# A change to a kernel

A Trainium2 kernel in Tile for eight cores. Each change is traced through the code before it is run; then its result is given, and at the end why.

## The inputs

From the reference program:

~~~python
D_MODEL = 1024
BATCH = 1
SEQ = 256
DEPTH = 2
GRID_W = 64
HEAD_DIM = 64
BRANCH_WIDTH = 512
N_BRANCHES = 4
FOURIER_GROUPS = 8
FOURIER_GROUP_DIM = BRANCH_WIDTH // FOURIER_GROUPS
GQA_Q_HEADS = 8
GQA_KV_HEADS = 2
MLSTM_HEADS = 4
MLSTM_HEAD_DIM = BRANCH_WIDTH // MLSTM_HEADS
MLSTM_CHUNK = 128
DIFF_HEADS = 4
DIFF_QK_DIM = 64
DIFF_V_DIM = 2 * DIFF_QK_DIM
REL_BUCKETS = 32
REL_MAX_DIST = 128
Q_BLOCK = 128
D_FF = 2816
CONV_W = 3
ROPE_BASE = 10000.0
EPS = 1e-6
A_W = BRANCH_WIDTH
B_Q_W = GQA_Q_HEADS * HEAD_DIM
B_KV_W = GQA_KV_HEADS * HEAD_DIM
C_W = BRANCH_WIDTH
C_GATE_W = 4 * MLSTM_HEADS
D_QK_W = DIFF_HEADS * 2 * DIFF_QK_DIM
D_V_W = DIFF_HEADS * DIFF_V_DIM
GATE_W = N_BRANCHES * D_MODEL
SPLIT_WIDTHS = (A_W, B_Q_W, B_KV_W, B_KV_W, C_W, C_W, C_W, C_W, C_GATE_W, D_QK_W, D_QK_W, D_V_W, GATE_W)
IN_WIDTH = A_W + B_Q_W + 2 * B_KV_W + 4 * C_W + C_GATE_W + 2 * D_QK_W + D_V_W + GATE_W
kernel_name = 'hybrid_fourier_gqa_mlstm_diffattn_encoder'
def setup_float32(seed: int = 0) -> dict:
    key = jax.random.key(0)
    ks = jax.random.split(key, 17)
    nrm = lambda k, shape: jax.random.normal(k, shape, F32)
    gate_base = jnp.array([0.0, 3.0, 0.0, 3.0], F32)[None, :, None]
    return {
        'x': nrm(ks[0], (BATCH, SEQ, D_MODEL)),
        'norm_mix_g': 1.0 + 0.02 * nrm(ks[1], (DEPTH, D_MODEL)),
        'w_in': nrm(ks[2], (DEPTH, D_MODEL, IN_WIDTH)) * D_MODEL ** -0.5,
        'mlstm_gate_bias': gate_base + 0.1 * nrm(ks[3], (DEPTH, 4, MLSTM_HEADS)),
        'qk_norm_g': 1.0 + 0.02 * nrm(ks[4], (DEPTH, 2, HEAD_DIM)),
        'mlstm_norm_g': 1.0 + 0.02 * nrm(ks[5], (DEPTH, BRANCH_WIDTH)),
        'diff_lambda': 0.1 * nrm(ks[6], (DEPTH, 4, DIFF_QK_DIM)),
        'diff_norm_g': 1.0 + 0.02 * nrm(ks[7], (DEPTH, DIFF_V_DIM)),
        'rel_bias': 0.5 * nrm(ks[8], (REL_BUCKETS, DIFF_HEADS)),
        'w_branch': nrm(ks[9], (DEPTH, N_BRANCHES, BRANCH_WIDTH, D_MODEL)) * BRANCH_WIDTH ** -0.5,
        'w_out': nrm(ks[10], (DEPTH, D_MODEL, D_MODEL)) * D_MODEL ** -0.5,
        'norm_ffn_g': 1.0 + 0.02 * nrm(ks[11], (DEPTH, D_MODEL)),
        'w_up': nrm(ks[12], (DEPTH, D_MODEL, 2 * D_FF)) * D_MODEL ** -0.5,
        'conv_w': nrm(ks[13], (DEPTH, CONV_W, D_FF)) * CONV_W ** -0.5,
        'conv_b': 0.02 * nrm(ks[14], (DEPTH, D_FF)),
        'w_down': nrm(ks[15], (DEPTH, D_FF, D_MODEL)) * D_FF ** -0.5,
        'final_norm_g': 1.0 + 0.02 * nrm(ks[16], (D_MODEL,)),
    }
def setup_float32(seed=0):
    import zlib
    import numpy as np
    out = dict(_drawn_inputs(seed))
    spreads = {}
    factors = {'qk_norm_g': 8.0,
     'mlstm_norm_g': 6.618,
     'diff_norm_g': 4.496,
     'norm_ffn_g': 2.754,
     'conv_b': 3.888,
     'final_norm_g': 2.871}
    for name, (base, spread) in spreads.items():
        noise = np.random.default_rng([zlib.crc32(name.encode()), seed]).standard_normal(out[name].shape)
        drawn = base * np.exp(spread * noise) if base else spread * noise
        out[name] = __import__('jax').numpy.asarray(drawn.astype(out[name].dtype))
    for name, factor in factors.items():
        out[name] = (out[name] * factor).astype(out[name].dtype)
    return out
def setup_inputs():
    return {k: jnp.asarray(v).astype(jnp.bfloat16) for k, v in setup_float32(0).items()}
~~~

## The kernel

This version passes the check below. Parts that the changes do not touch are left out, as marked.

~~~python
import math
import ml_dtypes
import numpy as np
import concourse.bass as bass
from concourse import mybir
BF = mybir.dt.bfloat16
F32 = mybir.dt.float32
HF = mybir.dt.float16
AF = mybir.ActivationFunctionType
ALU = mybir.AluOpType
AX = mybir.AxisListType
GROUPS = [list(range(8))]
EPS = 1e-6
NB16 = ml_dtypes.bfloat16
LOG=[]
def input_shard_spec():
    eight = ("core_a", "core_b", "hbm")
    return {
        "w_branch": (None, None, None, eight),
        "w_out": (None, None, eight),
        "w_down": (None, eight, None),
        "conv_w": (None, None, eight),
        "conv_b": (None, eight),
    }
def _rel_bucket(rel):
    half, max_exact = 16, 8
    n = np.abs(rel)
    nf = np.maximum(n, 1).astype(np.float32)
    large = max_exact + (
        np.log(nf / np.float32(max_exact)).astype(np.float32)
        / np.float32(math.log(128 / max_exact)) * np.float32(half - max_exact)
    ).astype(np.int32)
    large = np.minimum(large, half - 1)
    return np.where(rel > 0, half, 0) + np.where(n < max_exact, n, large)
ORDER = (
# ... lines 36 to 38 left out
def _tables():
# ... lines 40 to 51 left out
    for c in range(2):
# ... lines 53 to 66 left out
        for u, (off, sc) in enumerate([(c * 128, 0.125), (c * 128, 0.125), (0, 1.0), (128, 1.0)]):
            rope[:, u, 0] = tc_[off:off + 128] * sc
            rope[:, u, 1] = ts_[off:off + 128] * sc
    hot = np.zeros((2, 32, 384), np.float32)
    for c in range(2):
        j = np.arange(384)
        hot[c, _rel_bucket(j - 127 - 128 * c), j] = 1.0
    return dict(eye=np.concatenate([e, e[::-1]], 1).astype(NB16), kb=kb.astype(NB16), kh=kh, hot=hot.astype(NB16))
def kernel(tc, ins, outs):
    nc = tc.nc
    V, S, T, P, D = nc.vector, nc.scalar, nc.tensor, nc.gpsimd, nc.sync
    tabs = {k: nc.inline_tensor(v, name="t_" + k) for k, v in _tables().items()}
    out = outs[0]
    ET = mybir.EngineType
    with (
        tc.sbuf_pool(name="cst", bufs=1) as cp,
        tc.sbuf_pool(name="wts", bufs=1) as wp,
        tc.sbuf_pool(name="act", bufs=1) as ap,
        tc.sbuf_pool(name="tmp", bufs=1) as tp,
        tc.tile_pool(name="dr", bufs=1, space=bass.MemoryType.DRAM) as dp,
        tc.psum_pool(name="psJ", bufs=4) as pj,
        tc.psum_pool(name="psC", bufs=2) as pc,
        tc.psum_pool(name="psD", bufs=1) as pd,
        tc.psum_pool(name="psB", bufs=1) as pb,
    ):
        def cload(shape, dt, name, src, eng):
            t = cp.tile(shape, dt, name=name)
            eng.dma_start(out=t[:], in_=src)
            return t
        X = cp.tile([128, 2, 1024], BF, name="X")
# ... lines 97 to 103 left out
        c = pid % 2
        kb = cload([128, 768], BF, "kb", tabs["kb"][bass.ds(c, 1)].rearrange("o p f -> (o p) f"), S)
        ident, J = eye[:, 0:128], eye[:, 128:256]
        MASK = kb[:, 0:512].rearrange("p (k f) -> p k f", k=2)
        gbias = cload([128, 2, 16], BF, "gbias", ins["mlstm_gate_bias"][:, :, :].rearrange("l a b -> l (a b)").partition_broadcast(128), S)
        kf = cp.tile([128, 512], F32, name="kf")
        identf, TU, TL, ONE = (kf[:, i * 128:(i + 1) * 128] for i in range(4))
        mh = cp.tile([128, 4], F32, name="mh")
        P.memset(mh[:], -0.5)
        ones = cp.tile([128, 1], BF, name="ones")
        P.memset(ones[:], 1.0)
        zt = cp.tile([128, 512], BF, name="zt")
        dm = cp.tile([128, 1], F32, name="dm")
        P.memset(dm[:], 0.0)
        AL = [cp.tile([128, 260], BF, name=f"AL{i}") for i in range(3)]
        for i in range(3):
            P.memset(AL[i][:, 0:2], 0.0)
            P.memset(AL[i][:, 258:260], 0.0)
        hot = cload([32, 384], BF, "hot", tabs["hot"][bass.ds(c, 1)].rearrange("o p f -> (o p) f"), P)
        rb = cload([32, 4], BF, "rb", ins["rel_bias"][:, :], P)
        kh = cload([128, 1408], HF, "kh", tabs["kh"][bass.ds(c, 1)].rearrange("o p f -> (o p) f"), P)
        identh, CD, SD = kh[:, 0:128], kh[:, 128:256], kh[:, 256:384]
        rope = kh[:, 896:1408].rearrange("p (u t d) -> p u t d", u=4, t=2)
        CS = kh[:, 384:896].rearrange("p (k f) -> p k f", k=2)
        prx = cp.tile([20, 128], BF, name="prx")
        P.dma_start(out=prx[16:18], in_=ins["mlstm_norm_g"][:, bass.ds(h * 128, 128)])
        P.dma_start(out=prx[18:20], in_=ins["diff_norm_g"][:, :])
        P.dma_start(out=prx[0:16], in_=ins["norm_ffn_g"][:, :].flatten().rearrange("(r p) -> r p", p=128))
        gb = cload([128, 2, 2, 64], BF, "gb", ins["qk_norm_g"][:, :, :].partition_broadcast(128), P)
        lamt = cload([128, 2, 4, 64], BF, "lamt", ins["diff_lambda"][:, :, :].partition_broadcast(128), P)
        crow = cp.tile([8, 352], BF, name="crow")
        P.dma_start(out=crow[0:6], in_=ins["conv_w"][:, :, :].rearrange("l t f -> (l t) f"))
        P.dma_start(out=crow[6:8], in_=ins["conv_b"][:, :])
        gfin = cload([128, 128], BF, "gfin", ins["final_norm_g"][bass.ds(pid * 128, 128)].partition_broadcast(128), P)
        loads, later = [], []
        def issue(dst, src, depth, gate=()):
            i = D.dma_start(out=dst, in_=src)
            for g in gate:
                tc.add_manual_dep(i.ins, g.ins.name,
                                  mybir.DependencyInfo(mybir.DependencyClass.Sync, mybir.DependencyReason.DATA), reason="pace")
            if depth is not None and len(loads) >= depth:
                tc.add_manual_dep(i.ins, loads[-depth].ins.name,
                                  mybir.DependencyInfo(mybir.DependencyClass.Sync, mybir.DependencyReason.DATA), reason="pace")
            loads.append(i)
        def load(dst, src, depth=None):
            if depth == 0:
                later.append((dst, src))
            else:
                issue(dst, src, depth)
        def pump(n, depth, gate=()):
            for k in range(min(n, len(later))):
                issue(*later.pop(0), depth, gate if k == 0 else ())
        W = [dict() for _ in range(2)]
        def wtile(l, name, shape):
            W[l][name] = wp.tile(shape, BF, name="wu" if name == "wu" else f"{name}{l}")
            return W[l][name]
        def load_cols(dst, l, col, n, depth, split):
            win = ins["w_in"][l].rearrange("(k p) n -> p k n", p=128)
            step = 8 // split
            for k in range(0, 8, step):
                load(dst[:, k:k + step], win[:, k:k + step, bass.ds(col, n)] if not isinstance(col, int) else win[:, k:k + step, col:col + n], depth)
        def load_proj(l, depth, split):
            hh = h * 128
# ... lines 167 to 169 left out
            def one(name, off):
                load_cols(wtile(l, name, [128, 8, 128])[:], l, hh + off, 128, depth, split)
# ... lines 172 to 183 left out
        def load_mix(l, depth, split):
            for n in GORD:
                load_cols(wtile(l, f"G{n}", [128, 8, 128])[:], l, pid * 128 + 4880 + n * 1024, 128, depth, split)
            src = ins["w_branch"][l].rearrange("n (k p) m -> p (n k) m", p=128)
            for n in GORD:
                load(wtile(l, f"M{n}", [128, 4, 128])[:], src[:, n * 4:(n + 1) * 4], depth)
        def load_wo(l, depth):
            wo = wtile(l, "wo", [128, 8, 128])
            src = ins["w_out"][l].rearrange("(k p) m -> p k m", p=128)
            for k in range(0, 8, 4):
                load(wo[:, k:k + 4], src[:, k:k + 4], depth)
        def load_ffn(l, depth):
            wu = wtile(l, "wu", [128, 8, 704])
            src = ins["w_up"][l].rearrange("(k p) n -> p k n", p=128)
            for s in range(2):
                for k in range(0, 8, 4):
                    load(wu[:, k:k + 4, s * 352:(s + 1) * 352], src[:, k:k + 4, bass.ds(pid * 352 + s * 2816, 352)], depth)
            wd = wtile(l, "wd", [128, 3, 1024])
            for i in range(2):
                load(wd[:, i], ins["w_down"][l, i * 128:(i + 1) * 128], depth)
            load(wd[0:96, 2], ins["w_down"][l, 256:352], depth)
        FILL = (6, 2, 3, 3, 2, 4)
        GORD, YORD = (2, 0, 3, 1), (2, 0, 3, 1)
# ... lines 207 to 213 left out
        def rsq(out_, in_, n):
            P.tensor_tensor(out=out_, in0=in_, in1=mh[:, 0:n], op=ALU.pow)
        mxg = cp.tile([128, 16], F32, name="mxg")
        prc = cp.tile([128, 20], F32, name="prc")
        ccv = cp.tile([128, 3, 8], F32, name="ccv")
        gown = cp.tile([128, 4], F32, name="gown")
        ghalf = cp.tile([128, 2], F32, name="ghalf")
        ropeg = [cp.tile([128, 4, 2, 64], F32, name=f"ropeg{l}") for l in range(2)]
        lam = cp.tile([128, 2], F32, name="lam")
        gbf = cp.tile([128, 2, 4], F32, name="gbf")
        hog = cp.tile([128, 2], F32, name="hog")
        dgn = cp.tile([128, 2], F32, name="dgn")
        biasF = cp.tile([128, 256], BF, name="biasF")
        dg = [[[cp.tile([128, 128], BF, name=f"dg{l}{t}{i}") for i in range(3)] for t in range(3)] for l in range(2)]
        lam_init = [0.8 - 0.6 * math.exp(-0.3 * l) for l in range(2)]
        st = {}
        def warm(func):
            j = tp.tile([128, 1], F32, name="warm")
            S.activation(out=j[:], in_=dm[:], func=func)
        def keep_warm(n):
            ps = pd.tile([128, 512], F32, name="d")
            for _ in range(n):
                T.matmul(ps[:], zt[:, 0:128], zt[:], start=True, stop=True)
        cur = {}
        def open_exchange(dsts):
            if "ctx" in cur:
                cur["ctx"].__exit__(None, None, None)
            cur["ctx"] = tc.collective(replica_groups=GROUPS, shared_outs=dsts, sems=len(dsts))
            cur["cc"] = cur["ctx"].__enter__()
            cur["free"] = list(cur["cc"].sems)
        def gather(pairs, **how):
            cc = cur["cc"]
            for pay, dst in pairs:
                sem = cur["free"].pop(0)
                inc = cc.remote_dma_broadcast_einops(dst, pay, remote_sem=sem, **(how or dict(repeat="R p f -> S p R f")))
                cc.wait_inc(sem, inc, acquire=[dst])
        def send_x(pss, c1, g1, base, baseg, dst, sall, xname, nm, fill):
            xn = ap.tile([128, 256], F32, name=xname)
            pays, sqs = [], []
            pq = pc.tile([128, 512], F32, name="c")[:, 0:2]
            for j in range(2):
                sl = slice(j * 128, (j + 1) * 128)
                ps = pss(j)
                pay = tp.tile([128, 128], HF, name=f"pay{j}")
                last = V.scalar_tensor_tensor(out=pay[:], in0=ps, scalar=g1, in1=baseg[:, sl], op0=ALU.mult, op1=ALU.add)
                V.scalar_tensor_tensor(out=xn[:, sl], in0=ps, scalar=c1, in1=base[:, sl], op0=ALU.mult, op1=ALU.add)
                sq = tp.tile([128, 128], BF, name=f"sqs{j}")
# ... lines 261 to 268 left out
                sqs.append(sq)
            keep_warm(fill)
            for j in range(2):
                T.matmul(pq[:, j:j + 1], sqs[j][:], ones[:, 0:1], start=True, stop=True)
            sp = tp.tile([128, 2], F32, name="sp")
            V.tensor_copy(out=sp[:], in_=pq)
            gather([(pays[0][:], dst[:, 0]), (pays[1][:], dst[:, 1]), (sp[:], sall[:])])
            return xn
        def rstd_cols(sall, ssq=None):
            if ssq is None:
                ssq = tp.tile([128, 2], F32, name="ssq")
                V.tensor_reduce(out=ssq[:], in_=sall[:].rearrange("p r j -> p j r"), axis=AX.X, op=ALU.add)
            ms = ap.tile([128, 2], F32, name="ms")
            V.tensor_scalar(out=ms[:], in0=ssq[:], scalar1=1.0 / 1024, scalar2=EPS, op0=ALU.mult, op1=ALU.add)
            rc = ap.tile([128, 2], F32, name="rc")
            rsq(rc[:], ms[:], 2)
            return ms, rc
        def rows_mm(rc):
            ps = pc.tile([128, 512], F32, name="c")[:, 0:256]
            for j in range(2):
                T.matmul(ps[:, j * 128:(j + 1) * 128], rc[:, j:j + 1].to_broadcast([128, 128]), identf, start=True, stop=True)
            return ps
        def normed(po, ps_of, nm, post):
            junk = tp.tile([128, 128], F32, name=nm + "jk")
            so = tp.tile([128, 1], F32, name=nm + "so")
            S.activation(out=junk[:], in_=po, func=AF.Square, accum_out=so[:])
            yield
            s2 = tp.tile([128, 1], F32, name=nm + "s2")
            V.tensor_scalar(out=s2[:], in0=so[:], scalar1=1.0 / 128, scalar2=EPS, op0=ALU.mult, op1=ALU.add)
            ro = tp.tile([128, 1], F32, name=nm + "ro")
            rsq(ro[:], s2[:], 1)
            yield
            ob = tp.tile([128, 128], HF, name=nm + "ob")
# ... lines 302 to 308 left out
        def softmax_exp(pss, nm):
            mx = [tp.tile([128, 1], F32, name=f"{nm}mx{i}") for i in range(2)]
            pr = [tp.tile([128, 256], HF, name=f"{nm}p{i}") for i in range(2)]
            sm = tp.tile([128, 2], F32, name=nm + "sm")
            for i in range(2):
                V.tensor_reduce(out=mx[i][:], in_=pss[i], axis=AX.X, op=ALU.max, negate=True)
                yield
                S.activation(out=pr[i][:], in_=pss[i], func=AF.Exp, bias=mx[i][:], accum_out=sm[:, i:i + 1])
                yield
            return pr, sm
        def feat(ps, wt, q):
            u = st["u"]
            uf = u[:].rearrange("p j k t -> p (j k t)")
            for k in range(8):
                r = uf[:, bass.ds(tcc * 1024 + k * 128, 128)] if q is None else u[:, :, k, :] if q == 2 else u[:, q, k, :]
                T.matmul(ps, wt[:, k, :], r, start=(k == 0), stop=(k == 7))
        def toks(ps, wt, j):
            u = st["u"]
            uf = u[:].rearrange("p j k t -> p (j k t)")
            for k in range(8):
                T.matmul(ps, u[:, j, k, :] if j is not None else uf[:, bass.ds(tcc * 1024 + k * 128, 128)], wt[:, k, :], start=(k == 0), stop=(k == 7))
        def pjt():
            return pj.tile([128, 512], F32, name="j")
        def gen_r(l):
            if l == 1:
                st["rc_ms"] = rstd_cols(st["sall"])
            yield
            ps = rows_mm(st["rc_ms"][1])
            yield
            R = ap.tile([128, 256], F32, name="R")
            S.copy(out=R[:], in_=ps)
            st["R"] = R
            yield
            warm(AF.Exp)
            yield
        def gen_c(l):
            w = W[l]
            psg = pc.tile([128, 512], F32, name="c")[:, 0:32].rearrange("p (j g) -> p j g", j=2)
# ... lines 347 to 350 left out
            gs4 = tp.tile([128, 2, 4], F32, name="gs4")
            for j in range(2):
                V.scalar_tensor_tensor(out=gs4[:, j, :].unsqueeze(2), in0=psg[:, j, :].rearrange("p (g h) -> p g h", h=4)[:, :, bass.ds(vh, 1)],
                                       scalar=rc[:, j:j + 1], in1=gbf[:, l, :].unsqueeze(2), op0=ALU.mult, op1=ALU.add)
            yield
            gi = gs4[:].rearrange("p j (d t) -> p t d j", t=2)
            sp = tp.tile([128, 2, 2], F32, name="spl")
            S.activation(out=sp[:], in_=gi[:, 1], func=AF.Softplus, scale=-1.0)
            yield
            pcu = pc.tile([128, 512], F32, name="c")[:, 0:4].rearrange("p (d j) -> p d j", d=2)
            pcf, spf = pcu.rearrange("p d j -> p (d j)"), sp[:].rearrange("p d j -> p (d j)")
            T.matmul(pcf[:, 0:2], TU, spf[:, 0:2], start=True, stop=False)
            T.matmul(pcf[:, 2:4], TL, spf[:, 2:4], start=False, stop=False)
            T.matmul(pcf[:, 1:3], ONE, spf[:, 0:4:3], start=False, stop=True)
            yield
            ac = tp.tile([128, 2, 2], F32, name="ac")
            V.tensor_tensor(out=ac[:], in0=gi[:, 0], in1=pcu, op=ALU.add)
            bq = tp.tile([128, 2], F32, name="bq")
            V.tensor_copy(out=bq[:].unsqueeze(2), in_=pcu[:, :, bass.ds(vc, 1)])
            yield
            psa = pc.tile([128, 512], F32, name="c")[:].rearrange("p (d s) -> p d s", d=2)
            for d in range(2):
                for j in range(2):
                    T.matmul(psa[:, d, j * 128:(j + 1) * 128], ac[:, d, j:j + 1].to_broadcast([128, 128]), identf, start=True, stop=True)
            yield
            am = tp.tile([128, 2, 256], F32, name="am")
            mx_ = tp.tile([128, 2], F32, name="mx_")
            nm = tp.tile([128, 2], F32, name="nm")
# ... lines 379 to 384 left out
            wgt = [tp.tile([128, 256], F32, name=f"wgt{i}") for i in range(2)]
# ... lines 386 to 389 left out
            fl = tp.tile([128, 2], F32, name="fl")
            V.tensor_tensor(out=fl[:], in0=nm[:], in1=bq[:], op=ALU.add)
            yield
            fle = tp.tile([128, 2], F32, name="fle")
            S.activation(out=fle[:], in_=fl[:], func=AF.Exp)
            yield
            pqk = pc.tile([128, 512], F32, name="c")[:, 0:256]
            T.matmul(pqk, st["QO"][:, 0, :], st["KC"][:], start=True, stop=True)
            yield
            tf = tp.tile([128, 2, 256], BF, name="tf")
            den = tp.tile([128, 2], F32, name="den")
# ... lines 401 to 404 left out
            dn = tp.tile([128, 2], F32, name="dn")
# ... lines 406 to 409 left out
            rd = tp.tile([128, 2], F32, name="rd")
            V.reciprocal(out=rd[:], in_=dn[:])
            yield
            dC = tp.tile([128, 2, 128], BF, name="dC")
# ... lines 414 to 416 left out
            pw = pc.tile([128, 512], F32, name="c")[:, 0:256]
# ... lines 418 to 421 left out
            wT = tp.tile([128, 2, 128], BF, name="cwT")
            V.tensor_copy(out=wT[:].rearrange("p a b -> p (a b)"), in_=pw)
            yield
            po = pc.tile([128, 512], F32, name="c")[:, 0:128]
# ... lines 426 to 428 left out
            yield from normed(po, lambda: pc.tile([128, 1024], HF, name="c")[:, 0:128], "c",
                              lambda pt: st["ylast"].append(V.tensor_tensor(out=st["yo"][2][:], in0=pt, in1=st["OG"][:], op=ALU.mult)))
        def gen_q(l):
# ... lines 432 to 436 left out
            KC = tp.tile([128, 256], HF, name="KC")
# ... lines 438 to 445 left out
            QO = tp.tile([128, 2, 128], HF, name="QO")
            V.tensor_tensor(out=QO[:], in0=psq[:, 0:256].rearrange("p (a b) -> p a b", a=2), in1=st["R"][:, bass.ds(vc * 128, 128)].unsqueeze(1).to_broadcast([128, 2, 128]), op=ALU.mult)
            st["QO"] = QO
            yield
        def gen_v(l):
# ... lines 451 to 456 left out
            VC = tp.tile([128, 2, 128], HF, name="VC")
# ... lines 458 to 461 left out
            so_ = tp.tile([128, 128], F32, name="so_")
            S.activation(out=so_[:], in_=st["QO"][:, 1, :], func=AF.Tanh, scale=0.5)
            yield
            OG = tp.tile([128, 128], F32, name="OG")
# ... lines 466 to 468 left out
        def gen_y():
            gather([(st["yo"][n][:], st["Y"][n][:]) for n in YORD])
            yield
        def gen_d(l):
# ... lines 473 to 479 left out
            R = st["R"]
            KD = tp.tile([128, 256], HF, name="KD")
            V.scalar_tensor_tensor(out=KD[:], in0=psk[:, 0:256], scalar=0.125, in1=R[:], op0=ALU.mult, op1=ALU.mult)
            yield
            QD = tp.tile([128, 128], HF, name="QD")
            V.tensor_tensor(out=QD[:], in0=psk[:, 256:384], in1=R[:, bass.ds(vc * 128, 128)], op=ALU.mult)
            yield
            pss = [pd.tile([128, 512], F32, name="d")[:, 0:256], pjt()[:, 0:256]]
            for m in range(2):
                T.matmul(pss[m], J, biasF[:], start=True, stop=False)
                T.matmul(pss[m], QD[m * 64:(m + 1) * 64, :], KD[m * 64:(m + 1) * 64, :], start=False, stop=True)
            yield
            pr, sm = yield from softmax_exp(pss, "d")
            ri = tp.tile([128, 2], F32, name="dri")
            V.reciprocal(out=ri[:], in_=sm[:])
            yield
            dD = tp.tile([128, 2, 128], HF, name="dD")
# ... lines 497 to 499 left out
            pw = pd.tile([128, 512], F32, name="d")[:, 0:256]
# ... lines 501 to 504 left out
            wT = tp.tile([128, 2, 128], HF, name="dwT")
            S.copy(out=wT[:].rearrange("p a b -> p (a b)"), in_=pw)
            yield
            po = pd.tile([128, 512], F32, name="d")[:, 0:128]
# ... lines 509 to 511 left out
            yield from normed(po, lambda: pd.tile([128, 1024], HF, name="d")[:, 0:128], "d",
                              lambda pt: st["ylast"].append(V.tensor_scalar(out=st["yo"][3][:], in0=pt, scalar1=dgn[:, l:l + 1], scalar2=None, op0=ALU.mult)))
        def gen_e(l):
            psv = pjt()[:, 0:256].rearrange("p (a b) -> p a b", a=2)
            for j in range(2):
                toks(psv[:, j, :], W[l]["Dv"][:], j)
                yield
            rc = st["rc_ms"][1]
            VD = tp.tile([128, 2, 128], HF, name="VD")
            st["VD"] = VD
            for j in range(2):
                S.activation(out=VD[:, j, :], in_=psv[:, j, :], func=AF.Copy, scale=rc[:, j:j + 1])
            yield
        def gen_b(l):
            w = W[l]
            ps = pb.tile([128, 512], F32, name="b")
            qk = ps[:, 0:256].rearrange("p (a b) -> p a b", a=4)
            kv = ps[:, 128:384].rearrange("p (t j b) -> p j t b", t=2, j=2)
            for j in range(2):
                toks(kv[:, j], w["Bkv"][:], j)
                yield
            toks(ps[:, 0:128], w["Bq"][:], None)
            yield
            sq = tp.tile([128, 4, 64], F32, name="sq")
            S.activation(out=sq[:], in_=qk, func=AF.Square)
            yield
            ms, rc = st["rc_ms"]
            em = tp.tile([128, 4], F32, name="em")
            V.tensor_scalar(out=em[:, 0:2], in0=ms[:, bass.ds(vc, 1)].to_broadcast([128, 2]), scalar1=EPS, scalar2=None, op0=ALU.mult)
            V.tensor_scalar(out=em[:, 2:4], in0=ms[:], scalar1=EPS, scalar2=None, op0=ALU.mult)
            yield
            rg = ropeg[l]
            ss = tp.tile([128, 4], F32, name="ss")
            V.tensor_reduce(out=ss[:], in_=sq[:], axis=AX.X, op=ALU.add)
            yield
            s2 = tp.tile([128, 4], F32, name="ss2")
            V.scalar_tensor_tensor(out=s2[:], in0=ss[:], scalar=1.0 / 64, in1=em[:], op0=ALU.mult, op1=ALU.add)
            rs = tp.tile([128, 4], F32, name="rs")
            rsq(rs[:], s2[:], 4)
            yield
            ra = tp.tile([128, 4, 64], F32, name="ra")
            V.tensor_tensor(out=ra[:], in0=qk, in1=rg[:, :, 0, :], op=ALU.mult)
            yield
            rb2 = tp.tile([128, 4, 64], F32, name="rb2")
            V.tensor_tensor(out=rb2[:, :, 0:32], in0=qk[:, :, 32:64], in1=rg[:, :, 1, 0:32], op=ALU.mult)
            V.tensor_tensor(out=rb2[:, :, 32:64], in0=qk[:, :, 0:32], in1=rg[:, :, 1, 32:64], op=ALU.mult)
            yield
            VB = tp.tile([128, 2, 64], HF, name="VB")
            for j in range(2):
                S.activation(out=VB[:, j, :], in_=ps[:, 256 + j * 64:320 + j * 64], func=AF.Copy, scale=rc[:, j:j + 1])
            yield
            V.tensor_tensor(out=ra[:], in0=ra[:], in1=rb2[:], op=ALU.add)
            yield
            qkb = tp.tile([128, 4, 64], HF, name="qkb")
            V.tensor_tensor(out=qkb[:], in0=ra[:], in1=rs[:].unsqueeze(2).to_broadcast([128, 4, 64]), op=ALU.mult)
            yield
            pt = pb.tile([64, 1024], HF, name="b")[:, 0:512].rearrange("p (a b) -> p a b", a=4)
            for i in range(4):
                T.transpose(pt[:, i, :], qkb[:, i, :], identh)
            yield
            qkT = tp.tile([64, 4, 128], HF, name="qkT")
            V.tensor_copy(out=qkT[:], in_=pt)
            yield
            pss = [pb.tile([128, 512], F32, name="b")[:, 0:256], pjt()[:, 0:256]]
            for i in range(2):
                T.matmul(pss[i], qkT[:, i, :], qkT[:, 2:4, :], start=True, stop=True)
            yield
            pr, sm = yield from softmax_exp(pss, "b")
            ri = tp.tile([128, 2], F32, name="bri")
            V.reciprocal(out=ri[:], in_=sm[:])
            yield
            dB = tp.tile([128, 2, 128], HF, name="dB")
            for i in range(2):
                V.tensor_scalar(out=dB[:, i, :], in0=identh, scalar1=ri[:, i:i + 1], scalar2=None, op0=ALU.mult)
            yield
            pw = pb.tile([128, 512], F32, name="b")
            for i in range(2):
                for j in range(2):
                    T.matmul(pw[:, (i * 2 + j) * 128:(i * 2 + j + 1) * 128], pr[i][:, j * 128:(j + 1) * 128], dB[:, i, :], start=True, stop=True)
            yield
            pT = tp.tile([128, 4, 128], HF, name="pT")
            S.copy(out=pT[:].rearrange("p a b -> p (a b)"), in_=pw[:])
            yield
            py = pb.tile([128, 512], F32, name="b")[:, 0:128]
            for i in range(2):
                for j in range(2):
                    T.matmul(py[i * 64:(i + 1) * 64, :], VB[:, j, :], pT[:, i * 2 + j, :], start=(j == 0), stop=(j == 1))
            yield
            st["ylast"].append(S.copy(out=st["yo"][1][:], in_=py))
            yield
        def gen_a(l):
            ps = pjt()[:, 0:256].rearrange("p (a b) -> p a b", a=2)
            for j in range(2):
                toks(ps[:, j, :], W[l]["A"][:], j)
                yield
            rc = st["rc_ms"][1]
            A_ = tp.tile([128, 2, 128], HF, name="A_")
            for j in range(2):
                S.activation(out=A_[:, j, :], in_=ps[:, j, :], func=AF.Copy, scale=rc[:, j:j + 1])
            yield
            ps = pjt()[:, 0:256]
            for j in range(2):
                T.matmul(ps, A_[:, j, :], CS[:, j, :], start=(j == 0), stop=(j == 1))
            yield
            p1 = tp.tile([128, 256], HF, name="p1")
            S.copy(out=p1[:], in_=ps)
            yield
            ps = pjt()[:, 0:128]
            T.matmul(ps, CD, p1[:, 0:128], start=True, stop=False)
            T.matmul(ps, SD, p1[:, 128:256], start=False, stop=True)
            yield
            st["ylast"].append(S.copy(out=st["yo"][0][:], in_=ps))
            yield
        def gen_g(l):
            st["th"] = [ap.tile([128, 256], HF, name=f"th{n}") for n in range(4)]
            for n in GORD:
                ps = pjt()[:, 0:256]
                feat(ps, W[l][f"G{n}"][:], 2)
                yield
                gs = tp.tile([128, 256], F32, name="gs", bufs=2)
                V.tensor_tensor(out=gs[:], in0=ps, in1=st["R"][:], op=ALU.mult)
                yield
                S.activation(out=st["th"][n][:], in_=gs[:], func=AF.Tanh, scale=0.5)
                yield
        def gen_f():
            while True:
                keep_warm(1)
                yield
        def gen_x(l):
            xg = tp.tile([128, 256], F32, name="xg")
            V.tensor_scalar(out=xg[:], in0=st["xr"][:], scalar1=gown[:, 2 + l:3 + l], scalar2=None, op0=ALU.mult)
            st["xg"] = xg
            yield
        def gen_m(l):
            acc = None
            for q, n in enumerate(YORD[:3]):
                ps = pjt()[:, 0:256]
                for k in range(4):
                    T.matmul(ps, W[l][f"M{n}"][:, k, :], st["Y"][n][:, 2 * k:2 * k + 2, :], start=(k == 0), stop=(k == 3))
                yield
                pr_ = tp.tile([128, 256], F32, name="gbp", bufs=2)
                V.scalar_tensor_tensor(out=pr_[:], in0=st["th"][n][:], scalar=1.0, in1=ps, op0=ALU.add, op1=ALU.mult)
                yield
                if acc is None:
                    acc = pr_
                else:
                    nacc = tp.tile([128, 256], F32, name="acc", bufs=2)
                    V.tensor_tensor(out=nacc[:], in0=acc[:], in1=pr_[:], op=ALU.add)
                    acc = nacc
                    yield
            n = YORD[3]
            st["mg"] = [tp.tile([128, 128], HF, name=f"mg{j}") for j in range(2)]
            for j in range(2):
                ps = pjt()[:, 0:128]
                for k in range(4):
                    T.matmul(ps, W[l][f"M{n}"][:, k, :], st["Y"][n][:, 2 * k + j, :], start=(k == 0), stop=(k == 3))
                yield
                pr_ = tp.tile([128, 128], F32, name=f"gbl{j}")
                V.scalar_tensor_tensor(out=pr_[:], in0=st["th"][n][:, j * 128:(j + 1) * 128], scalar=1.0, in1=ps, op0=ALU.add, op1=ALU.mult)
                yield
                V.tensor_tensor(out=st["mg"][j][:], in0=acc[:, j * 128:(j + 1) * 128], in1=pr_[:], op=ALU.add)
                yield
        def run(order, **gens):
            g = dict(gens)
            for k in order:
                n0=len(nc.cur_bb.bb.instructions); next(g[k]); ii=list(nc.cur_bb.bb.instructions); LOG.append((order is ORDER[1],k,[(i.name,str(i.engine),type(i).__name__) for i in ii[n0:]]))
        ctx = tc.manual_schedule(engines={ET.PE, ET.Activation, ET.DVE, ET.SP})
        ctx.__enter__()
        V.memset(zt[:], 0.0)
        keep_warm(13)
        vpid = V.partition_id()
        tpid = T.partition_id()
        vc = vpid % 2
        vh = vpid // 2
        tcc = tpid % 2
        ppt = pc.tile([128, 1024], BF, name="c")[:, 0:16]
        T.transpose(ppt, prm[:], ident[0:16, 0:16])
        V.tensor_copy(out=mxg[:], in_=ppt)
        u = ap.tile([128, 2, 8, 128], HF, name="um")
        ssq0 = tp.tile([128, 2], F32, name="ssq0")
        V.memset(ssq0[:], 0.0)
        for j in range(2):
            jk = tp.tile([128, 1024], BF, name="jkx")
            S.activation(out=jk[:], in_=X[:, j], func=AF.Square, accum_out=ssq0[:, j:j + 1])
        for g in range(4):
            pt = pj.tile([128, 1024], BF, name="j")[:, 0:512].rearrange("p (a b) -> p a b", a=2)
            for k in range(2):
                kk = g * 2 + k
                for j in range(2):
                    T.transpose(pt[:, k, j * 128:(j + 1) * 128], X[:, j, kk * 128:(kk + 1) * 128], ident)
                if g < 3:
                    V.tensor_scalar(out=u[:, :, kk, :], in0=pt[:, k].rearrange("p (j t) -> p j t", j=2), scalar1=mxg[:, kk:kk + 1], scalar2=None, op0=ALU.mult)
                else:
                    S.activation(out=u[:, :, kk, :], in_=pt[:, k].rearrange("p (j t) -> p j t", j=2), func=AF.Copy, scale=mxg[:, kk:kk + 1])
            keep_warm(1)
        hb = pd.tile([128, 512], F32, name="d")[0:4, 0:384]
        T.matmul(hb, rb[:], hot[:], start=True, stop=True)
        st["rc_ms"] = rstd_cols(None, ssq0)
        hbs = tp.tile([4, 384], BF, name="hbs")
        V.tensor_copy(out=hbs[:], in_=hb)
        hbd = dp.tile([4, 384], BF, name="hbd")
        P.dma_start(out=hbd[:], in_=hbs[:])
        P.dma_start(out=biasF[:], in_=bass.AP(tensor=hbd[:].tensor, offset=hbd[bass.ds(h, 1)].offset, ap=[[1, 128], [1, 256]]))
        V.tensor_copy(out=kf[:, 0:128], in_=ident)
        V.tensor_copy(out=kf[:, 128:384], in_=kb[:, 512:768])
        V.memset(ONE, 1.0)
        pt = pc.tile([128, 1024], BF, name="c")[:, 0:256]
        for j in range(2):
            T.transpose(pt[:, j * 128:(j + 1) * 128], X[:, j, bass.ds(tpid * 128, 128)], ident)
        xr = ap.tile([128, 256], F32, name="xr0")
        V.tensor_copy(out=xr[:], in_=pt)
        V.tensor_copy(out=gbf[:].unsqueeze(3), in_=gbias[:].rearrange("p l (g h) -> p l g h", h=4)[:, :, :, bass.ds(vh, 1)])
        warm(AF.Softplus)
        def set_rope(l):
            rg = ropeg[l]
            for u0, gi in ((0, 0), (2, 1)):
                V.tensor_tensor(out=rg[:, u0:u0 + 2, 0, :], in0=rope[:, u0:u0 + 2, 0, :],
                                in1=gb[:, l, gi:gi + 1, :].to_broadcast([128, 2, 64]), op=ALU.mult)
                V.tensor_tensor(out=rg[:, u0:u0 + 2, 1, 0:32], in0=rope[:, u0:u0 + 2, 1, 0:32],
                                in1=gb[:, l, gi:gi + 1, 32:64].to_broadcast([128, 2, 32]), op=ALU.mult)
                V.tensor_tensor(out=rg[:, u0:u0 + 2, 1, 32:64], in0=rope[:, u0:u0 + 2, 1, 32:64],
                                in1=gb[:, l, gi:gi + 1, 0:32].to_broadcast([128, 2, 32]), op=ALU.mult)
        def gen_setup():
            set_rope(0)
            yield
            ppt = pd.tile([128, 1024], BF, name="d")[:, 0:20]
            T.transpose(ppt, prx[:], ident[0:20, 0:20])
            yield
            V.tensor_copy(out=prc[:], in_=ppt)
            V.tensor_scalar(out=hog[:], in0=prc[:, 16:18], scalar1=0.5, scalar2=None, op0=ALU.mult)
            for l in range(2):
                V.tensor_scalar(out=dgn[:, l:l + 1], in0=prc[:, 18 + l:19 + l], scalar1=1.0 - lam_init[l], scalar2=None, op0=ALU.mult)
            yield
            lamp = tp.tile([128, 4, 64], F32, name="lamp")
            lv = lamt[:].rearrange("p l (a b) d -> p (l a) b d", b=2)
            V.tensor_tensor(out=lamp[:], in0=lv[:, :, 0, :], in1=lv[:, :, 1, :], op=ALU.mult)
            lams = tp.tile([128, 4], F32, name="lams")
            V.tensor_reduce(out=lams[:], in_=lamp[:], axis=AX.X, op=ALU.add)
            yield
            lame = tp.tile([128, 4], F32, name="lame")
            S.activation(out=lame[:], in_=lams[:], func=AF.Exp)
            yield
            for l in range(2):
                V.scalar_tensor_tensor(out=lam[:, l:l + 1], in0=lame[:, 2 * l + 1:2 * l + 2], scalar=-lam_init[l],
                                       in1=lame[:, 2 * l:2 * l + 1], op0=ALU.add, op1=ALU.subtract)
            yield
            ppt = pd.tile([128, 1024], BF, name="d")[:, 0:24]
            for i in range(3):
                m = 128 if i < 2 else 96
                T.transpose(ppt[0:m, i * 8:(i + 1) * 8], crow[:, i * 128:i * 128 + m], ident[0:8, 0:8])
                V.tensor_copy(out=ccv[0:m, i, :], in_=ppt[0:m, i * 8:(i + 1) * 8])
            for i in range(2):
                V.tensor_copy(out=gown[:, i:i + 1], in_=mxg[:, bass.ds(vpid + i * 8, 1)])
                V.tensor_copy(out=gown[:, 2 + i:3 + i], in_=prc[:, bass.ds(vpid + i * 8, 1)])
            V.tensor_scalar(out=ghalf[:], in0=gown[:, 2:4], scalar1=0.5, scalar2=None, op0=ALU.mult)
            yield
        def set_diag(l):
            for i in range(3):
                m = 128 if i < 2 else 96
                for t in range(3):
                    V.tensor_scalar(out=dg[l][t][i][0:m, 0:m], in0=ident[0:m, 0:m], scalar1=ccv[0:m, i, l * 3 + t:l * 3 + t + 1], scalar2=None, op0=ALU.mult)
        st["xr"] = xr
        for l in range(2):
            w = W[l]
            L = str(l)
            st["u"] = u
            st["ylast"] = []
            st["Y"] = [ap.tile([128, 8, 128], HF, name=f"Y{n}") for n in range(4)]
            MG = [ap.tile([128, 8, 128], HF, name=f"MG{j}") for j in range(2)]
            v = ap.tile([128, 2, 8, 128], HF, name="vf")
            sall = ap.tile([128, 8, 2], F32, name="sallf")
            open_exchange([st["Y"][n][:] for n in YORD] + [MG[0][:], MG[1][:], v[:, 0], v[:, 1], sall[:]])
            st["yo"] = [ap.tile([128, 128], HF, name=f"yo{n}") for n in range(4)]
            gens = dict(r=gen_r(l), c=gen_c(l), q=gen_q(l), v=gen_v(l), d=gen_d(l), e=gen_e(l), b=gen_b(l), a=gen_a(l),
                        g=gen_g(l), x=gen_x(l), m=gen_m(l), y=gen_y())
            if l == 0:
                gens["s"] = gen_setup()
                gens["f"] = gen_f()
            run(ORDER[l], **gens)
            warm(AF.Gelu_apprx_tanh)
            pump(2, 2, st["ylast"])
            pump(2, 1)
            gather([(st["mg"][j][:], MG[j][:]) for j in range(2)])
            set_diag(l)
            if l == 0:
                set_rope(1)
            keep_warm(FILL[0])
            def wo_mm(j):
                ps = pjt()[:, 0:128]
                for k in range(8):
                    T.matmul(ps, w["wo"][:, k, :], MG[j][:, k, :], start=(k == 0), stop=(k == 7))
                return ps
            xr2 = send_x(wo_mm, 0.5, ghalf[:, l:l + 1], st["xr"][:], st["xg"][:], v, sall, "xr2" + L, "f", FILL[1])
            DR = [ap.tile([128, 8, 128], BF, name=f"DR{j}") for j in range(2)]
            if l == 0:
                un = ap.tile([128, 2, 8, 128], HF, name="um")
                st["sall"] = ap.tile([128, 8, 2], F32, name="sallm")
                open_exchange([DR[0][:], DR[1][:], un[:, 0], un[:, 1], st["sall"][:]])
            else:
                FX = [ap.tile([128, 8, 128], BF, name=f"FX{j}") for j in range(2)]
                sallf = [ap.tile([128, 8, 1], F32, name=f"sallF{j}") for j in range(2)]
                open_exchange([DR[0][:], DR[1][:], FX[0][:], sallf[0][:], FX[1][:], sallf[1][:]])
            wu, wd = w["wu"], w["wd"]
            MM = [128, 128, 96]
            hT = ap.tile([128, 3, 256], BF, name="hT")
            _, rc2 = rstd_cols(sall)
            keep_warm(FILL[2])
            def up(ps, s, i, j):
                for k in range(8):
                    r = v[:, :, k, :] if j == 2 else v[:, j, k, :]
                    T.matmul(ps[0:MM[i]], wu[:, k, s * 352 + i * 128:s * 352 + i * 128 + MM[i]], r, start=(k == 0), stop=(k == 7))
                return ps
            pa_ = [pjt()[:, 0:256] for _ in range(3)]
            for j in range(2):
                for i in range(3):
                    up(pa_[i][:, j * 128:(j + 1) * 128], 0, i, j)
                    if j == 1 and i == 0:
                        psr = rows_mm(rc2)
                        R2 = ap.tile([128, 256], F32, name="R")
                        S.copy(out=R2[:], in_=psr)
            for i in range(3):
                V.tensor_tensor(out=AL[i][0:MM[i], 2:258], in0=pa_[i][0:MM[i]], in1=R2[0:MM[i]], op=ALU.mult)
            if l == 0:
                xg2 = tp.tile([128, 256], F32, name="xg")
                V.tensor_scalar(out=xg2[:], in0=xr2[:], scalar1=gown[:, 1:2], scalar2=None, op0=ALU.mult)
            geR, lin = [], []
            def conv(i):
                m = MM[i]
                pcv = pc.tile([128, 512], F32, name="c")[:, 0:256]
                for t in range(3):
                    T.matmul(pcv[0:m], dg[l][t][i][0:m, 0:m], AL[i][0:m, 1 + t:257 + t], start=(t == 0), stop=(t == 2))
                ge = tp.tile([128, 256], F32, name=f"ge{i}")
                S.activation(out=ge[0:m], in_=pcv[0:m], func=AF.Gelu_apprx_tanh, bias=ccv[0:m, i, 6 + l:7 + l])
                gr = tp.tile([128, 256], F32, name=f"gr{i}")
                V.tensor_tensor(out=gr[0:m], in0=ge[0:m], in1=R2[0:m], op=ALU.mult)
                geR.append(gr)
            def hmul(i):
                V.tensor_tensor(out=hT[0:MM[i], i, :], in0=geR[i][0:MM[i]], in1=lin[i][0:MM[i]], op=ALU.mult)
            lin.append(up(pjt()[:, 0:256], 1, 0, 2))
            conv(0)
            lin.append(up(pjt()[:, 0:256], 1, 1, 2))
            hmul(0)
            conv(1)
            lin.append(up(pjt()[:, 0:256], 1, 2, 2))
            hmul(1)
            conv(2)
            hmul(2)
            if l == 0:
                warm(AF.Softplus)
            DP = [ap.tile([128, 8, 128], BF, name=f"DP{j}") for j in range(2)]
            pds = [[pjt()[:].rearrange("p (a b) -> p a b", a=4) for _ in range(2)] for _ in range(2)]
            def down(j, i):
                for g in range(2):
                    for q in range(4):
                        col = (g * 4 + q) * 128
                        T.matmul(pds[j][g][:, q, :], wd[0:MM[i], i, col:col + 128], hT[0:MM[i], i, j * 128:(j + 1) * 128],
                                 start=(i == 0 and q == 0), stop=(i == 2 and q == 3))
            for j in range(2):
                for i in range(3):
                    down(j, i)
                S.copy(out=DP[j][:, 0:4, :], in_=pds[j][0])
                V.tensor_copy(out=DP[j][:, 4:8, :], in_=pds[j][1])
            gather([(DP[j][:], DR[j][:]) for j in range(2)], rearrange="R p S f -> S p R f")
            keep_warm(FILL[3])
            if l == 0:
                def sum_mm(j):
                    ps = pjt()[:, 0:128]
                    for k in range(8):
                        T.matmul(ps, ident, DR[j][:, k, :], start=(k == 0), stop=(k == 7))
                    return ps
                u = un
                st["xr"] = send_x(sum_mm, 1.0, gown[:, 1:2], xr2[:], xg2[:], u, st["sall"], "xr1", "m", FILL[4])
                keep_warm(FILL[5])
            else:
                ctx.__exit__(None, None, None)
                ctx = tc.manual_schedule(engines={ET.PE, ET.Activation, ET.DVE, ET.SP, ET.Pool})
                ctx.__enter__()
                pairs = []
                for j in range(2):
                    ps = pjt()[:, 0:128]
                    T.matmul(ps, xr2[:, j * 128:(j + 1) * 128], identf, start=True, stop=False)
                    for k in range(8):
                        T.matmul(ps, DR[j][:, k, :], ident, start=False, stop=(k == 7))
                    xo = tp.tile([128, 128], BF, name=f"xo{j}")
                    V.tensor_tensor(out=xo[:], in0=ps, in1=gfin[:], op=ALU.mult)
                    sp = tp.tile([128, 1], F32, name=f"spf{j}")
                    jk = tp.tile([128, 128], F32, name="jkf")
                    S.activation(out=jk[:], in_=ps, func=AF.Square, accum_out=sp[:])
                    pairs += [(xo[:], FX[j][:]), (sp[:], sallf[j][:])]
                gather(pairs)
                for j in range(2):
                    ssq = tp.tile([128, 1], F32, name=f"ssqf{j}")
                    V.tensor_reduce(out=ssq[:], in_=sallf[j][:].rearrange("p r o -> p (r o)"), axis=AX.X, op=ALU.add)
                    ms = tp.tile([128, 1], F32, name=f"msf{j}")
                    V.tensor_scalar(out=ms[:], in0=ssq[:], scalar1=1.0 / 1024, scalar2=EPS, op0=ALU.mult, op1=ALU.add)
                    rf = tp.tile([128, 1], F32, name=f"rf{j}")
                    rsq(rf[:], ms[:], 1)
                    o = tp.tile([128, 1024], BF, name=f"of{j}")
# ... lines 910 to 914 left out
~~~

## The check

Each version is built for the chip and then run in the instruction-level simulator with its race detector on. The run must end, and the outputs must be finite and agree with the reference within bounds. A version can fail by a data race, a semaphore race, a deadlock, NaN or inf, wrong values, a read of memory that it has not written, or a refusal by the build. The simulator fills memory that was never written with NaN and refuses most reads of bytes that still belong to an earlier tile. Tile gives a tile its slot at its first write; tiles of one tag take their slots in the order in which the code first writes them, while other ready work may be reordered; a deadlock over slots is found when the kernel is built.

## Change 1, to the kernel above

~~~diff
--- before.py
+++ after.py
@@ -678,7 +678,9 @@
         ctx = tc.manual_schedule(engines={ET.PE, ET.Activation, ET.DVE, ET.SP})
         ctx.__enter__()
         V.memset(zt[:], 0.0)
-        keep_warm(13)
+        ssq0 = tp.tile([128, 2], F32, name="ssq0")
+        V.memset(ssq0[:], 0.0)
+        keep_warm(11)
         vpid = V.partition_id()
         tpid = T.partition_id()
         vc = vpid % 2
@@ -688,8 +690,6 @@
         T.transpose(ppt, prm[:], ident[0:16, 0:16])
         V.tensor_copy(out=mxg[:], in_=ppt)
         u = ap.tile([128, 2, 8, 128], HF, name="um")
-        ssq0 = tp.tile([128, 2], F32, name="ssq0")
-        V.memset(ssq0[:], 0.0)
         for j in range(2):
             jk = tp.tile([128, 1024], BF, name="jkx")
             S.activation(out=jk[:], in_=X[:, j], func=AF.Square, accum_out=ssq0[:, j:j + 1])
@@ -699,19 +699,14 @@
                 kk = g * 2 + k
                 for j in range(2):
                     T.transpose(pt[:, k, j * 128:(j + 1) * 128], X[:, j, kk * 128:(kk + 1) * 128], ident)
-                if g < 3:
+            for k in range(2):
+                kk = g * 2 + k
+                if kk % 4 != 3:
                     V.tensor_scalar(out=u[:, :, kk, :], in0=pt[:, k].rearrange("p (j t) -> p j t", j=2), scalar1=mxg[:, kk:kk + 1], scalar2=None, op0=ALU.mult)
                 else:
                     S.activation(out=u[:, :, kk, :], in_=pt[:, k].rearrange("p (j t) -> p j t", j=2), func=AF.Copy, scale=mxg[:, kk:kk + 1])
             keep_warm(1)
-        hb = pd.tile([128, 512], F32, name="d")[0:4, 0:384]
-        T.matmul(hb, rb[:], hot[:], start=True, stop=True)
         st["rc_ms"] = rstd_cols(None, ssq0)
-        hbs = tp.tile([4, 384], BF, name="hbs")
-        V.tensor_copy(out=hbs[:], in_=hb)
-        hbd = dp.tile([4, 384], BF, name="hbd")
-        P.dma_start(out=hbd[:], in_=hbs[:])
-        P.dma_start(out=biasF[:], in_=bass.AP(tensor=hbd[:].tensor, offset=hbd[bass.ds(h, 1)].offset, ap=[[1, 128], [1, 256]]))
         V.tensor_copy(out=kf[:, 0:128], in_=ident)
         V.tensor_copy(out=kf[:, 128:384], in_=kb[:, 512:768])
         V.memset(ONE, 1.0)
@@ -737,6 +732,13 @@
             ppt = pd.tile([128, 1024], BF, name="d")[:, 0:20]
             T.transpose(ppt, prx[:], ident[0:20, 0:20])
             yield
+            hb = pd.tile([128, 512], F32, name="d")[0:4, 0:384]
+            T.matmul(hb, rb[:], hot[:], start=True, stop=True)
+            hbs = tp.tile([4, 384], BF, name="hbs")
+            V.tensor_copy(out=hbs[:], in_=hb)
+            hbd = dp.tile([4, 384], BF, name="hbd")
+            P.dma_start(out=hbd[:], in_=hbs[:])
+            P.dma_start(out=biasF[:], in_=bass.AP(tensor=hbd[:].tensor, offset=hbd[bass.ds(h, 1)].offset, ap=[[1, 128], [1, 256]]))
             V.tensor_copy(out=prc[:], in_=ppt)
             V.tensor_scalar(out=hog[:], in0=prc[:, 16:18], scalar1=0.5, scalar2=None, op0=ALU.mult)
             for l in range(2):
~~~

### Trace

1. Hunks in the diff's order.
 - Hunk 1: `ssq0` (pool `tp`, [128, 2] F32) and its `V.memset` move ahead of the warm-up matmuls; `keep_warm(13)` becomes `keep_warm(11)`.
 - Hunk 2: the old `ssq0` lines go.
 - Hunk 3: the evacuation of `pt` (tag `j`) moves to a second `k` loop and picks its engine by `kk % 4 != 3`. The block `hb`, `hbs`, `hbd`, two `P.dma_start` leaves the preamble.
 - Hunk 4: that block enters `gen_setup`, after the `yield` that follows `T.transpose(ppt, prx[:], ...)` and before `V.tensor_copy(out=prc[:], in_=ppt)`. It touches PSUM tag `d`, SBUF `hbs` and `biasF`, and DRAM `hbd`.

2. Hunk 1, `ssq0`. Does the zero still come before the accumulation? The memset is now earlier in DVE order, and `S.activation(..., accum_out=ssq0[:, j:j + 1])` follows for j = 0, 1. `rstd_cols(None, ssq0)` then reads both columns. The name has one tile and one slot, and no other allocation of it is printed. The line `V.memset(ssq0[:], 0.0)` comes before both activations either way.

3. Hunk 1, the warm-up. `keep_warm(11)` allocates one `d` tile and issues 11 matmuls, each with `start=True`, from `zt`, which `V.memset(zt[:], 0.0)` fills first. Nothing reads that tile. Two fewer matmuls change only time.

4. Hunk 3, the evacuation loop.
 - g = 0: kk = 0 and 1 both go to DVE.
 - g = 1: kk = 2 goes to DVE and kk = 3 to ScalarE.
 - g = 2: kk = 4 and 5 go to DVE.
 - g = 3: kk = 6 goes to DVE and kk = 7 to ScalarE.
 Every kk from 0 to 7 is written once into `u[:, :, kk, :]`. Each half `pt[:, k]` holds 256 bf16 values, which the four transposes of the first loop have written by then.

5. Can DVE and ScalarE now collide on the bank of `pt`? At g = 1 and g = 3 both engines read one bank, and the Trainium skill's page on PSUM says that two engines reading one bank and quadrant at once collide. Tile, however, orders same-bank accesses of two engines within one tensor, so the `S.activation` read follows the `V.tensor_scalar` read. Legality holds as well: PSUM source, fp16 SBUF output, and an F32 [128, 1] scale from `mxg`. The two writes into `u` name different kk blocks.

6. Hunk 3, the removed preamble block. Which waits go with it? On PE, the `hb` matmul waited for the loads of `rb` and `hot`. On DVE, the `hbs` copy waited for that matmul. Neither guarded another buffer: `kf`, `xr` and `gbf` have their own sources. The two DMA lines keep their relative order in the moved block. The reader of `biasF` is `T.matmul(pss[m], J, biasF[:], ...)` in `gen_d`. Whether the second `s` step comes before that read in code depends on `ORDER`, which is left out, so that question stays open and the verdict does not rest on it.

7. Hunk 4, the slots of tag `d`. The pool is `tc.psum_pool(name="psD", bufs=1)`. Both `pd.tile([128, 1024], BF, name="d")` and `pd.tile([128, 512], F32, name="d")` take 2048 bytes per partition, which is one bank, and they share the single slot. The pools add up to 4 + 2 + 1 + 1 = 8 banks, so there is no second place for a `d` tile.

8. Running `gen_setup` by hand.
 - First `next`: only `set_rope(0)` runs.
 - Second `next`: `ppt` is created, and `T.transpose(ppt, prx[:], ...)` is its first write, so `ppt` holds the slot. The generator yields.
 - Third `next`, in code order:
   - PE: `T.matmul(hb, rb[:], hot[:], start=True, stop=True)`, the first write of `hb`, which needs the slot.
   - DVE: `V.tensor_copy(out=hbs[:], in_=hb)`.
   - Pool: two DMAs.
   - DVE: `V.tensor_copy(out=prc[:], in_=ppt)`, the last read of `ppt`.

9. When is the slot of `ppt` free? Its release depends on every accessor, and the copy into `prc` is one. The name `ppt` is not rebound before that copy, so the copy does read the tile of the second step. `hb` therefore cannot be first written until the `prc` copy has finished.

10. Can the `prc` copy run ahead of the `hbs` copy? Both are DVE instructions, and the block runs under `tc.manual_schedule(engines={ET.PE, ET.Activation, ET.DVE, ET.SP})`, entered before `run(ORDER[l], **gens)`. DVE is in the set, so its instructions keep code order: `hbs` first, `prc` second. The Trainium skill's page on TensorE describes the VectorE queue as strict FIFO, so nothing in hardware lifts the later copy over the earlier one.

11. The chain of waits closes:
 - the `hb` matmul waits for the release of `ppt`;
 - that release waits for the `prc` copy;
 - the `prc` copy stands behind the `hbs` copy on DVE;
 - the `hbs` copy waits for the `hb` matmul.
 This is a cycle of one slot and one in-order queue.

12. Does an `f` or other `d`-tag step between the second and third `s` steps break it? A `keep_warm(1)` there would first write another `d` tile on PE, which also needs the release of `ppt`. The `hb` matmul would stand behind it on PE, so the cycle only grows. Before the change such a step was harmless, because the `prc` copy on DVE depended only on the transpose. The old `hb` was written and copied before `ppt` was first written, so `hb` and `ppt` never met. No interleaving hidden in `ORDER` can put the `prc` copy ahead of `hbs`, since no `yield` separates them.

13. Could this show up as a stale read of `ppt` instead? That would need `hb` to take the bank while `ppt` still has a reader. The release rule of step 9 forbids that, so the wait comes first. Memory and operands of the moved lines are otherwise legal: `hb` uses 4 partitions with 384 fp32 = 1536 bytes per partition in one bank, and DVE evacuates it to SBUF before the Pool DMA.

14. Weighing. The `ssq0` move, the engine split and the shorter warm-up close. The order of `biasF` against `gen_d` is open but would matter only in a kernel that gets built. The slot cycle on tag `d` is certain on every schedule, and the build is where a deadlock over slots is found. The forecast is a deadlock from `hb` being written while `ppt` awaits its copy into `prc`.

Verdict before the run: it deadlocks (chance of passing: 3 in 100).

### Result

The version deadlocked.

~~~text
concourse.bass_interp.DeadlockException: Deadlock detected!
Tile d_426 (needed by I-427, InstMatmult from kernel.py::236) is waiting for a slot of tag 'd' (without tag= or offset=, a tile's tag is its name) of pool 'psD' (bufs=1); all of that tag's slots are held by d_421.
If the tiles on a line above must be live at the same time, raise bufs= for their tag or give some of them another tag.
Core 0, ins I-429, InstMatmult from kernel.py::236 deadlocked waiting for instruction I-427, InstMatmult from kernel.py::236 to start in instruction I-429
Core 0, ins I-431, InstMatmult from kernel.py::736 deadlocked waiting for instruction I-429, InstMatmult from kernel.py::236 to start in instruction I-431
Core 0, ins I-433, InstTensorCopy from kernel.py::738 deadlocked waiting for instruction I-431, InstMatmult from kernel.py::736 to complete in instruction I-433
Core 0, ins I-433, InstTensorCopy from kernel.py::738 deadlocked waiting for instruction I-429, InstMatmult from kernel.py::236 to start in instruction I-433
Core 0, ins I-435, InstDMACopy from kernel.py::740 deadlocked waiting for instruction I-433, InstTensorCopy from kernel.py::738 to complete in instruction I-435
Core 0, ins I-436, InstDMACopy from kernel.py::741 deadlocked waiting for instruction I-435, InstDMACopy from kernel.py::740 to complete in instruction I-436
Core 0, ins I-437, InstTensorCopy from kernel.py::742 deadlocked waiting for instruction I-433, InstTensorCopy from kernel.py::738 to start in instruction I-437
Core 0, ins I-438, InstTensorScalarPtr from kernel.py::743 deadlocked waiting for instruction I-437, InstTensorCopy from kernel.py::742 to complete in instruction I-438
Core 0, ins I-439, InstTensorScalarPtr from kernel.py::745 deadlocked waiting for instruction I-437, InstTensorCopy from kernel.py::742 to complete in instruction I-439
Core 0, ins I-439, InstTensorScalarPtr from kernel.py::745 deadlocked waiting for instruction I-438, In
~~~

## Trying a fix

Steps 8 to 12 found it: `d_421` is `ppt`, `d_426` the `keep_warm` tile of step 12, I-431 `hb`, I-433 `hbs`, I-437 the `prc` copy. The message's last line is cut. One cure is to put the `prc` copy before `hbs` on DVE; swapping them keeps the block in `gen_setup`.

~~~diff
--- before.py
+++ after.py
@@ -733,4 +733,5 @@
             T.transpose(ppt, prx[:], ident[0:20, 0:20])
             yield
+            V.tensor_copy(out=prc[:], in_=ppt)
             hb = pd.tile([128, 512], F32, name="d")[0:4, 0:384]
             T.matmul(hb, rb[:], hot[:], start=True, stop=True)
@@ -740,5 +741,4 @@
             P.dma_start(out=hbd[:], in_=hbs[:])
             P.dma_start(out=biasF[:], in_=bass.AP(tensor=hbd[:].tensor, offset=hbd[bass.ds(h, 1)].offset, ap=[[1, 128], [1, 256]]))
-            V.tensor_copy(out=prc[:], in_=ppt)
             V.tensor_scalar(out=hog[:], in0=prc[:, 16:18], scalar1=0.5, scalar2=None, op0=ALU.mult)
             for l in range(2):
~~~

The `prc` copy then needs only the transpose, so it frees `ppt`; the warm-up tiles and `hb` take the slot in turn, and `hbs` frees it again. No tile is added. The open risk is `ORDER`: a `d` tile of `gen_d` live at this step, or `biasF` written after its reader. The near-adjacent instruction numbers make this step likely fall well before `gen_d` reaches either. Chance of passing: 88 in 100.

The patched version passed the check.

The run confirms that the swap ends the wait and that the order of `biasF` before `gen_d` holds in the simulator; the patched version was not run on a chip. The patch cures the fault and gives up no part of the change; the `hb` matmul waits for the `prc` copy, as the one slot requires. Placing the block ahead of the second step's `ppt` is another possible place. No hunk was tested alone. The near-adjacent instruction numbers show only that few instructions lie between the warm-up matmuls and `hb`; where `gen_d` falls is set by the left-out `ORDER`.

## Why change 1 failed

A tile takes its slot at its first write and keeps it until its last use has finished; with `bufs=1`, that use may not stand, on an in-order engine, behind work that waits for a later tile of the same tag. The slot rule and the code's `manual_schedule` give this. In the first kernel `hb` was copied out in the preamble, before `ppt` was written, so no `hb` work stood between the first write of `ppt` and its `prc` copy.

On a chip. The build stops while the instructions are being ordered, so no program exists and nothing reaches a chip.

The trace in hindsight. Step 14 puts the cause on "`hb` being written while `ppt` awaits its copy", while the tile that the message finds waiting belongs to `keep_warm`, the case of step 12. This is a matter of which tile waits first. Steps 9 to 11 hold without any such step, from the printed lines alone. Step 6 is wrong on one point: the moved block stands after the second `yield` of `gen_setup`, so it runs in the third `s` step, as step 8 lists it, and not in the second. Its doubt about `biasF` against `gen_d` rested on the left-out `ORDER`. The patched version keeps the block in `gen_setup`, so that placement passes in the simulator.

To carry over. When a block that writes a new tile of a tag comes between the first write and the last use of the tile that holds that tag's only slot, check whether that last use stands behind the block on an in-order engine. Check also which other steps, such as `keep_warm`, ask for the same slot across a `yield`.
